# A change to a kernel

A Trainium2 kernel in raw Bass. Each change is traced through the code before it is run; then its result is given, and at the end why.

## The inputs

From the reference program:

~~~python
D_MODEL = 1024
BATCH = 1
SEQ = 256
DEPTH = 1
CHUNK = 64
D_CONV = 512
CONV_WIDTH = 31
N_HEADS = 8
HEAD_DIM = 64
D_ATTN = N_HEADS * HEAD_DIM
D_MIX = D_CONV + D_ATTN
Q_BLOCK = 128
D_FF = 2816
EPS = 1e-6
N_IN = 2 * D_CONV + 3 * D_ATTN + N_HEADS
DEPTH_2 = 2
PLE_DIM = 256
N_A_LAYERS = DEPTH_2 // 2
N_B_LAYERS = DEPTH_2 - N_A_LAYERS
GDN_HEADS = 8
GDN_HEAD_DIM = 128
GDN_WIDTH = GDN_HEADS * GDN_HEAD_DIM
CONV_WIDTH_2 = 4
GDN_CHUNK = 64
SB_HEADS = 8
SB_HEAD_DIM = 128
SB_WIDTH = SB_HEADS * SB_HEAD_DIM
SB_BLOCK = 128
FFN_HIDDEN = -(-8 * D_MODEL // (3 * 256)) * 256
_drawn_inputs = setup_inputs
def setup_inputs(seed=0):
    out = dict(first_inputs(seed))
    for name, value in second_inputs(seed + 1).items():
        if name != "x":
            out[name + "_2"] = value
    return out
def setup_inputs(seed=0):
    import zlib
    import numpy as np
    out = dict(_drawn_inputs(seed))
    spreads = {}
    factors = {'conv_ln_b': 4.036,
     'ffn2_norm': 3.006,
     'ln_mix_2': 3.091,
     'ln_ffn_2': 3.456,
     'ln_ple_2': 8.0,
     'gdn_norm_2': 5.851,
     'kv_norm_2': 5.529,
     'k_norm_2': 8.0,
     'sb_q_norm_2': 8.0}
    for name, (base, spread) in spreads.items():
        noise = np.random.default_rng([zlib.crc32(name.encode()), seed]).standard_normal(out[name].shape)
        drawn = base * np.exp(spread * noise) if base else spread * noise
        out[name] = __import__('jax').numpy.asarray(drawn.astype(out[name].dtype))
    for name, factor in factors.items():
        out[name] = (out[name] * factor).astype(out[name].dtype)
    return out
~~~

## The kernel

This version passes the check below. Parts that the changes do not touch are left out, as marked.

~~~python
from contextlib import ExitStack
import math
import concourse.bass as bass
from concourse import mybir
F32 = mybir.dt.float32
F32R = mybir.dt.float32r
ALU = mybir.AluOpType
ACT = mybir.ActivationFunctionType
AX_X = mybir.AxisListType.X
P = 128
EPS = 1e-6
BIG = 1e30
def build_program(nc, a, out):
    SEQ, D = a["x"].shape[1:]
    NT = SEQ // P
    KD = D // P
    KF = a["ffn1_w2"].shape[1] // P
    NBLK = KF // 2
    DC = a["conv_b"].shape[1]
    CT = DC // P
    TAPS = a["conv_w"].shape[1]
    PAD = TAPS - 1
# ... lines 23 to 25 left out
    HG = H2 // 4
    W4 = a["gdn_conv_2"].shape[1]
    PAD4 = W4 - 1
    QKV = 3 * H2
    PLE = a["p_2"].shape[3]
    RAW, SPLIT = 4, 3
    SLOT = 4 * 512
    slots, first = [], {}
    BESIDE = NBLK - 2
    def stream_gate_up(name, w, ple=None):
        first[name] = len(slots)
        v = w.rearrange("(k p) (g n) -> p k g n", p=P, g=2)
        for j in range(NBLK):
            if ple is not None and j == BESIDE:
                stream_wide(f"ple_p{ple}", a["ple_w_proj_2"][ple])
            for h in range(2):
                slots.append([(("k", k), v[:, 4 * h + k, :, j * 256:(j + 1) * 256]) for k in range(4)])
    def stream_blocks(name, w, blocks):
        first[name] = len(slots)
        v = w.rearrange("(k p) n -> p k n", p=P)
        for c in blocks:
            for h in range(2):
                slots.append([(("rows", 4), v[:, 4 * h:4 * h + 4, c * 512:(c + 1) * 512])])
    def stream_wide(name, w, pairs=None):
        first[name] = len(slots)
        v = w.rearrange("(k p) n -> p k n", p=P)
        for s in pairs or range(w.shape[0] // (2 * P)):
            slots.append([(("rows", 2), v[:, 2 * s:2 * s + 2, :])])
# ... lines 54 to 56 left out
    MIX_PAIRS = (2, 3, 0, 1)
# ... lines 58 to 72 left out
    NSLOT = len(slots)
    def up_slot(f, j):
        return first[f"up{f}"] + 2 * j + (1 if f >= 2 and j >= BESIDE else 0)
    WIDE = ["down0", "mix_out", "down1", "gdn_out", "down2", "ple_g0", "sb_out", "down3", "ple_g1"]
    wide_slots = {n: (KF if n[:4] == "down" else KD) // 2 for n in WIDE}
    NORM = [a["ffn1_norm"][0], a["mix_norm"][0], a["ffn2_norm"][0], a["final_norm"], a["ln_mix_2"][0],
            a["ln_ffn_2"][0], a["ln_ple_2"][0], a["kv_norm_2"], a["ln_mix_2"][1], a["ln_ffn_2"][1],
            a["ln_ple_2"][1]]
    FINAL = 3
    gain_before = {"up0": [0], "mix": [1], "up1": [2], "gdn": [3, 4], "up2": [5], "ple_p0": [6],
                   "kv": [7, 8], "up3": [9], "ple_p1": [10]}
    TURN = ["n0", "n1", "n2", "n4", "gdn", "n5", "n6", "n7", "n8", "sb", "n9", "n10"]
    turn_of_up = ["n0", "n2", "n5", "n9"]
    with ExitStack() as ctx:
        def sb(name, shape, dt=F32):
            return ctx.enter_context(nc.sbuf_tensor(name, shape, dt))
        made = {}
        def sem(name):
            if name not in made:
                made[name] = ctx.enter_context(nc.semaphore(name))
            return made[name]
        ONCE = {
# ... lines 95 to 99 left out
        def did(name):
            return sem(next(engine for engine, names in ONCE.items() if name in names))
        def once(name):
            engine, names = next((engine, names) for engine, names in ONCE.items() if name in names)
            return sem(engine), names.index(name) + 1
        bank = [ctx.enter_context(nc.psum_tensor(f"bank{i}", [P, 512], F32)) for i in range(8)]
# ... lines 106 to 108 left out
        X = sb("X", [P, NT, D])
        xs = sb("xs", [P, NT, D])
        with ExitStack() as lent:
            core_hi, core_lo = (lent.enter_context(nc.sbuf_tensor(n, [P, KD * SEQ], F32)) for n in ("core_hi", "core_lo"))
# ... lines 113 to 134 left out
        GDNG, KG, QG = range(3)
        def region(always, *turns):
            got = []
            with ExitStack() as phase:
                got += [phase.enter_context(nc.sbuf_tensor(n, s, d)) for n, s, d in always]
                for specs in turns:
                    with ExitStack() as turn:
                        got += [turn.enter_context(nc.sbuf_tensor(n, s, d)) for n, s, d in specs]
            return got
# ... lines 144 to 161 left out
        LNG, LNB, ONG = range(3)
# ... lines 163 to 179 left out
        def units(flat, n):
            return [flat[:, i * 512:(i + 1) * 512].rearrange("p (h c) -> p h c", h=4) for i in range(n)]
        flat = {name: x.rearrange("p a b -> p (a b)") for name, x in
                (("xs", xs[:]), ("u4", u4[:]), ("y4", y4[:]))}
        tu0, tu1, aq1, l1 = units(v_or_TU, 2 * HG), units(core_hi, 2 * HG), units(core_lo, 2 * HG), units(flat["xs"], HG)
        T, U = tu0[:HG] + tu1[:HG], tu0[HG:] + tu1[HG:]
        A_, QK = [AT[:, g] for g in range(HG)] + aq1[:HG], [QKT[:, g] for g in range(HG)] + aq1[HG:]
        Lm = units(flat["y4"], HG) + l1
        Y = [x[:, i * 256:(i + 1) * 256] for x in (flat["u4"], flat["xs"][:, HG * 512:]) for i in range(HG)]
        UNITS = NT * HG
        vn = sq4[:, 0:2, :].rearrange("p a t -> p (a t)").rearrange("p (h c) -> p h c", h=4)
        vne = sq4[:, 2:4, :].rearrange("p a t -> p (a t)").rearrange("p (h c) -> p h c", h=4)
        DG, DEC = (dg, vn), (dec, vne)
        r2, tq = dg, dec
        o2 = xs
        prod4 = S[:].rearrange("p h c -> p (h c)")[:, 0:3 * SEQ].rearrange("p (b t) -> p b t", b=3)
        G_, GL, ROWA, ROWQ, COL, CKS, CQS, CVN, BETA, TMP = range(10)
        raw_in = [sem(f"raw_in{i}") for i in range(RAW)]
        w_hi, w_lo, w_used = sem("w_hi"), sem("w_lo"), sem("w_used")
        def out_bank(t, h):
            return bank[(6, 7, 2, 3)[2 * t + h]]
        arrived, total = [], [0] * RAW
        for w, pieces in enumerate(slots):
            total[w % RAW] += 16 * len(pieces)
            arrived.append(total[w % RAW])
        def turn(name):
            return TURN.index(name)
        def turned_in(name, t):
            return 2 * [x for x in TURN if x != "sb"].index(name) + t + 1
        def nth(n, t):
            if n in (FINAL, FINAL + 1):
                return 2 * FINAL + 2 * t + n - FINAL + 1
            return 2 * (n - (n > 8)) + t + 1
        def last_group(name):
            return first[name] + wide_slots[name] - SPLIT
        N_LOADS = 12
        block = ctx.enter_context(nc.Block())
        @block.sync
        def _(sp):
            def load_consts():
                done = sem("consts_in")
                sp.dma_start(row_chan[:], a["conv_b"][0].rearrange("(c p) -> c p", p=P)).then_inc(done, 16)
                sp.dma_start(row_tap[:], a["conv_w"][0]).then_inc(done, 16)
                sp.dma_start(row_tap4[:], a["gdn_conv_2"][0]).then_inc(done, 16)
                sp.dma_start(attn_gain[:], a["out_norm_attn"][0].partition_broadcast(P)).then_inc(done, 16)
                sp.dma_start(forget_b[:], a["forget_b"][0].partition_broadcast(P)).then_inc(done, 16)
                sp.dma_start(a_log[:], a["gdn_a_log_2"][0].partition_broadcast(P)).then_inc(done, 16)
# ... lines 227 to 234 left out
            for w, pieces in enumerate(slots):
# ... lines 236 to 254 left out
                if w == first["mix"] + 8:
                    sp.wait_ge(w_used, first["mix"])
                    for i, name in enumerate(("conv_ln_g", "conv_ln_b", "out_norm_conv")):
                        sp.dma_start(ln_row[:, i, :], a[name][0].partition_broadcast(P)).then_inc(sem("m_rows"), 16)
                if w >= RAW:
                    sp.wait_ge(w_lo, w - RAW + 1)
                dst = raw[w % RAW]
                for (kind, k), src in pieces:
                    if kind == "rows":
                        view = dst[:].rearrange("p (k n) -> p k n", k=k)
                    else:
                        view = dst[:, k * 512:(k + 1) * 512].rearrange("p (g n) -> p g n", g=2)
                    sp.dma_start(view, src).then_inc(raw_in[w % RAW], 16)
            for t in range(NT):
                sp.wait_ge(sem("x_ready"), 2 * (len(WIDE) - 1) + t + 1)
                sp.dma_start(out[0, t * P:(t + 1) * P, :], X[:, t, :]).then_inc(sem("stored"), 16)
            sp.wait_ge(sem("stored"), 16 * NT)
        def wait_wide(eng, m, t):
            if t == 0:
                eng.wait_ge(sem("wide_mm0"), m + 1)
            else:
                eng.wait_ge(w_used, first[WIDE[m]] + wide_slots[WIDE[m]])
        def z_bank(h):
            return bank[(h + 2) % 8]
        @block.scalar
        def _(act):
            split_to = [0]
            steps = [0]
            def step(ins):
                steps[0] += 1
                ins.then_inc(sem("act_step"), 1)
                act.wait_ge(sem("act_step"), steps[0])
            def split(n):
                while split_to[0] < min(n, NSLOT):
                    w = split_to[0]
                    act.wait_ge(raw_in[w % RAW], arrived[w])
                    if w >= SPLIT:
                        act.wait_ge(w_used, w - SPLIT + 1)
                    act.activation(whi[w % SPLIT][:], raw[w % RAW][:], ACT.Copy).then_inc(w_hi, 1)
                    split_to[0] += 1
            def norm_sum(n, t, ready, value):
                act.wait_ge(ready, value)
                i = turn(f"n{max(n, 4) if n == FINAL else n}")
                if i:
                    act.wait_ge(sem("turn_T"), 4 * (i - 1) + 2 * t + 2)
                act.activation(xs[:, t, :], X[:, t, :], ACT.Square,
                               accum_out=sumsq[:, 2 * n + t:2 * n + t + 1]).then_inc(sem("norm_ss"), 1)
            def turn_hi(name, t, dst=None):
                dst = dst or xThi
                for b in range(2):
                    act.wait_ge(sem("turn_T"), 4 * turn(name) + 2 * t + b + 1)
                    act.activation(dst[:, 4 * b:4 * b + 4, t * P:(t + 1) * P],
                                   bank[4 + b][:].rearrange("p (k c) -> p k c", k=4),
                                   ACT.Copy).then_inc(sem("turn_hi"), 1)
            def norm(n, m, follows, dst=None, before=None):
                for t in range(NT):
                    if before:
                        before(t)
                    if m is None:
                        norm_sum(n, t, sem(f"x_in{t}"), 16)
                    elif n == FINAL + 1:
                        norm_sum(n, t, sem("final_x"), t + 1)
                    elif n != 8:
                        norm_sum(n, t, sem("x_ready"), 2 * m + t + 1)
                    if t == 0 and follows:
                        split(first[follows] + 1)
                    turn_hi(f"n{n}", t, dst)
                    if t == 0 and follows:
                        split(first[follows] + 2)
            def ffn(f):
                def hidden_hi(j):
                    act.wait_ge(sem("ffn_T"), NBLK * f + j + 1)
                    act.activation(hThi[:, 2 * j:2 * j + 2, :], bank[4 + j % 2][:].rearrange("p (k c) -> p k c", k=2),
                                   ACT.Copy).then_inc(sem("ffn_hi"), 1)
                for j in range(NBLK):
                    s = up_slot(f, j)
                    beside = f >= 2 and j == BESIDE
                    if f >= 2 and j == BESIDE - 2:
                        act.wait_ge(sem("p_T"), f - 1)
                        act.activation(pThi[:].rearrange("p k t -> p (k t)"), bank[6][:], ACT.Copy).then_inc(sem("p_hi"), 1)
                    if beside:
                        e = first[f"ple_p{f - 2}"]
                        split(e + SPLIT)
                        for t in range(NT):
                            act.wait_ge(*((sem("pp_mm0"), f - 1) if t == 0 else (w_used, e + 1)))
                            for h in range(2):
                                ins = act.activation(pp[:, t, h * 512:(h + 1) * 512], bank[6 + h][:], ACT.Copy)
# ... lines 342 to 345 left out
                    for t in range(NT):
                        if t == 0:
                            act.wait_ge(sem("ffn_mm0"), NBLK * f + j + 1)
                        else:
                            split(s + 1 + SPLIT)
                            act.wait_ge(w_used, s + 2)
                        if f or j >= 2:
                            act.wait_ge(sem("ffn_h"), 2 * (NBLK * f + j - 2) + t + 1)
                        act.activation(silu[:, j % 2, t, :], bank[2 * (j % 2) + t][:, 0:256],
                                       ACT.Silu).then_inc(sem("ffn_silu"), 1)
# ... lines 356 to 363 left out
            def mixer1():
                s = first["mix"]
                split(s + 1 + SPLIT)
                act.wait_ge(w_used, s + 2)
                for t in range(NT):
                    ins = act.activation(a_nat[:, t, :], bank[t][:], ACT.Copy)
                ins.then_inc(did("m_a"), 1)
                split(s + 3 + SPLIT)
                act.wait_ge(w_used, s + 4)
                for i in range(2):
                    ins = act.activation(gs[:, 2 * i:2 * i + 2, :].rearrange("p c t -> p (c t)"), bank[2 + i][:], ACT.Sigmoid)
# ... lines 375 to 379 left out
                split(s + 5 + SPLIT)
                act.wait_ge(w_used, s + 6)
                act.wait_ge(*once("m_zero_q"))
                for i in range(2):
# ... lines 384 to 390 left out
                split(s + 7 + SPLIT)
                act.wait_ge(w_used, s + 8)
                for i in range(2):
                    ins = act.activation(kT[:, 2 * i:2 * i + 2, :].rearrange("p c t -> p (c t)"), bank[i][:], ACT.Copy)
# ... lines 395 to 398 left out
                for h in range(H1 + 2):
# ... lines 400 to 408 left out
                    if h == 1:
                        split(s + 9 + SPLIT)
                        act.wait_ge(w_used, s + 10)
                        for t in range(NT):
                            ins = act.activation(v1[:, t, :], bank[2 + t][:], ACT.Copy)
# ... lines 414 to 447 left out
            def mixer2():
# ... lines 449 to 454 left out
                for b in range(2):
                    split(s + 2 * b + 1 + SPLIT)
                    act.wait_ge(w_used, s + 2 * b + 2)
                    for t in range(NT):
                        ins = act.activation(sg[:, t, b * 512:(b + 1) * 512], bank[2 * b + t][:], ACT.Silu)
# ... lines 460 to 462 left out
                for b in range(6):
                    split(s + 2 * b + 1 + SPLIT)
                    if b == 5:
# ... lines 466 to 471 left out
                        for g in range(HG):
                            act.wait_ge(sem("g_kn"), g + 1)
                            act.activation(knat[:, 4 * g:4 * g + 4, :].rearrange("p h c -> p (h c)"), bank[4 + g][:], ACT.Copy)\
                                .then_inc(sem("g_knat"), 1)
                    act.wait_ge(w_used, s + 2 * b + 2)
                    if b:
                        act.wait_ge(sem("g_conv"), 3 * W4 * b)
# ... lines 479 to 517 left out
                def head_squares(t):
                    if t:
                        act.wait_ge(sem("g_oss"), t)
                        act.wait_ge(sem("r_o1"), HG)
                    else:
                        act.wait_ge(sem("r_o_in"), HG)
                    act.activation(bv[:, 0, :], o2[:, t, :], ACT.Square).then_inc(sem("g_osq"), 1)
# ... lines 525 to 539 left out
            def embed(i, m_before, n):
                norm(n, m_before, f"ple_g{i}")
                m = WIDE.index(f"ple_g{i}")
                split(last_group(f"ple_g{i}") + SPLIT)
                def gate(t):
                    wait_wide(act, m, t)
                    for h in range(2):
                        ins = act.activation(gate_s[:, t, h * 512:(h + 1) * 512], out_bank(t, h)[:], ACT.Sigmoid)
                    ins.then_inc(sem("gate_s"), 1)
                return gate
            def mixer3(gate):
                s = first["kv"]
                def evacuate(b, dst):
                    for t in range(NT):
                        ins = act.activation(dst[:, t, (b % 2) * 512:(b % 2 + 1) * 512], bank[2 * (b % 2 if b < 4 else 0) + t][:],
                                             ACT.Copy)
                    ins.then_inc(sem("s_kqv"), 1)
                def squares(i):
                    for t in range(NT):
                        if 2 * i + t:
                            act.wait_ge(sem("s_kss"), 2 * i + t)
                        act.wait_ge(sem("s_kqv"), 2 * i + 2)
                        act.activation(sq_s[:], kn[:, t, :], ACT.Square).then_inc(sem("s_sq"), 1)
                def turned_heads(i, dst):
                    for t in range(NT):
                        for b in range(2):
                            act.wait_ge(sem("s_kT"), 4 * i + 2 * t + b + 1)
                            act.activation(dst[:, 4 * b:4 * b + 4, t * P:(t + 1) * P],
                                           bank[4 + b][:].rearrange("p (k c) -> p k c", k=4), ACT.Copy).then_inc(sem("s_kT_in"), 1)
                def exp_abs(heads):
                    for h in heads:
                        act.wait_ge(sem("sb_z"), h + 1)
                        act.activation(sab[:, h, :], z_bank(h)[:, 0:384], ACT.Abs).then_inc(sem("sb_abs"), 1)
                    for h in heads:
                        act.wait_ge(sem("sb_abs"), h + 1)
                        act.activation(sab[:, h, :], sab[:, h, :], ACT.Exp, scale=-1.0).then_inc(sem("sb_exp"), 1)
                def ln(heads):
                    for h in heads:
                        act.wait_ge(sem("sb_exp"), h + 1)
                        act.activation(sab[:, h, :], sab[:, h, :], ACT.Ln, bias=1.0).then_inc(sem("sb_ln"), 1)
                def weights(heads):
                    for h in heads:
                        act.wait_ge(sem("sb_sfx"), h + 1)
                        act.activation(sab[:, h, :], z_bank(h)[:, 0:384], ACT.Exp).then_inc(sem("sb_w"), 1)
# ... lines 584 to 594 left out
                split(s + 5 + SPLIT)
                act.wait_ge(w_used, s + 6)
                act.wait_ge(sem("s_rows"), 2)
                evacuate(2, kn)
                split(s + 7 + SPLIT)
                act.wait_ge(w_used, s + 8)
                evacuate(3, kn)
                turned_heads(0, skT)
                split(s + 8 + SPLIT)
                squares(1)
                split(s + 9 + SPLIT)
                act.wait_ge(w_used, s + 10)
                evacuate(4, vs)
                split(s + 10 + SPLIT)
# ... lines 609 to 611 left out
                split(s + 11 + SPLIT)
                act.wait_ge(w_used, s + 12)
                evacuate(5, vs)
                split(s + 12 + SPLIT)
# ... lines 616 to 648 left out
        def y4_free(b):
            return (sem("g_sq"), b) if b <= 4 else (sem("g_v"), b - 4)
        @block.gpsimd
        def _(pool):
            steps = [0]
            def step(ins):
                steps[0] += 1
                ins.then_inc(sem("pool_step"), 1)
                pool.wait_ge(sem("pool_step"), steps[0])
            def select(ap, cmp, fill, base, pattern, by_partition):
                return pool.affine_select(out=ap, in_=ap, compare_op=cmp, fill=fill, base=base, pattern=pattern,
                                          channel_multiplier=by_partition)
            sums, added = [0], []
            def taps(prod, dst, src, n, weight, bias=None):
                def product(k):
                    q = len(added)
                    if q >= 3:
                        pool.wait_ge(sem("pool_sum"), added[q - 3])
                    pool.tensor_tensor(prod[:, q % 3, :], src(k), weight(k).broadcast_to([P, SEQ]), ALU.mult)\
                        .then_inc(sem("pool_prod"), 1)
                    added.append(base + k + 1)
# ... lines 670 to 691 left out
            def root(dst, mean, sums, width, names, value):
                pool.wait_ge(sem(names[0]), value)
                step(pool.tensor_scalar(mean, sums, 1.0 / width, EPS, ALU.mult, ALU.add))
                pool.tensor_tensor(dst, mean, half[:, 0:sums.shape[-1]], ALU.pow).then_inc(sem(names[1]), 1)
            def norm(n, tiles=range(NT)):
                for t in tiles:
                    c = slice(2 * n + t, 2 * n + t + 1)
                    root(rstd[:, c], meansq[:, c], sumsq[:, c], D, ("norm_ss", "norm_rstd"), nth(n, t))
            def mixer1():
                norm(1)
                pool.wait_ge(w_used, first["mix"])
                pool.memset(u[:, :, 0:PAD], 0.0).then_inc(did("m_zero_u"), 1)
                pool.memset(qz[:], 0.0).then_inc(did("m_zero_q"), 1)
# ... lines 705 to 713 left out
            def mixer2():
                for t in range(NT):
                    norm(FINAL, (t,))
                    norm(FINAL + 1, (t,))
                pool.wait_ge(w_used, first["gdn"])
                pool.memset(u4[:, :, 0:PAD4], 0.0).then_inc(did("g_zero"), 1)
                pool.memset(maskT[:], 0.0)
# ... lines 721 to 730 left out
                def diagonal(n):
                    q, i = n // 2, n % 2
                    t, g = q // HG, q % HG
                    pool.tensor_tensor(DG[i][:], ident[:].unsqueeze(1).broadcast_to([P, 4, P]),
                                       vec[:, ROWA + i, t, 4 * g:4 * g + 4].unsqueeze(2).broadcast_to([P, 4, P]),
                                       ALU.mult).then_inc(sem("g_dg"), 1)
# ... lines 737 to 761 left out
            def mixer3():
                norm(7)
                pool.wait_ge(w_used, first["kv"])
                pool.memset(smask[:], 1.0)
                pool.memset(sbig[:], 0.0)
# ... lines 767 to 785 left out
        def _(dve):
            split_to = [0]
            steps = [0]
            def step(ins):
                steps[0] += 1
                ins.then_inc(sem("dve_step"), 1)
                dve.wait_ge(sem("dve_step"), steps[0])
            def split(n):
                while split_to[0] < min(n, NSLOT):
                    w = split_to[0]
                    dve.wait_ge(w_hi, w + 1)
                    dve.tensor_tensor(wlo[w % SPLIT][:], raw[w % RAW][:], whi[w % SPLIT][:].bitcast(F32),
                                      ALU.subtract).then_inc(w_lo, 1)
                    split_to[0] += 1
            def norm_scale(n, t):
                if n == 8:
                    dve.wait_ge(sem("turn_T"), 4 * turn("n7") + 2 * t + 2)
                else:
                    dve.wait_ge(sem("norm_rstd"), nth(n, t))
                c = 2 * (7 if n == 8 else n) + t
                dve.wait_ge(sem(f"gain_in{n % 2}"), 16 * (n // 2 + 1))
                dst = X if n == FINAL else xs
                dve.scalar_tensor_tensor(out=dst[:, t, :], in0=X[:, t, :], scalar=rstd[:, c:c + 1],
                                         in1=gain[n % 2][:], op0=ALU.mult, op1=ALU.mult)\
                   .then_inc(sem("final_x" if n == FINAL else "turn_in"), 1)
            def turn_lo(name, t, hi=None, lo=None):
                hi, lo = hi or xThi, lo or xTlo
                for b in range(2):
                    dve.wait_ge(sem("turn_hi"), 4 * turn(name) + 2 * t + b + 1)
                    part = (slice(None), slice(4 * b, 4 * b + 4), slice(t * P, (t + 1) * P))
                    dve.tensor_tensor(lo[part], bank[4 + b][:].rearrange("p (k c) -> p k c", k=4),
                                      hi[part].bitcast(F32), ALU.subtract).then_inc(sem("turn_lo"), 1)
            def norm(n, follows, hi=None, lo=None, before=None):
                for t in range(NT):
                    if t and n in (4, 7):
                        split(first[follows] + 2)
                    if before:
                        before(t)
                    if t and follows:
                        split(first[follows] + 2)
                    norm_scale(n, t)
                    if t == 0 and follows:
                        split(first[follows] + 1)
                    turn_lo(f"n{n}", t, hi, lo)
            def residual(name, scale):
                m = WIDE.index(name)
                def add(t):
                    wait_wide(dve, m, t)
                    for h in range(2):
                        ins = dve.scalar_tensor_tensor(
                            out=X[:, t, h * 512:(h + 1) * 512], in0=out_bank(t, h)[:], scalar=scale,
                            in1=X[:, t, h * 512:(h + 1) * 512], op0=ALU.mult, op1=ALU.add)
                    ins.then_inc(sem("x_ready"), 1)
                split(last_group(name) + SPLIT)
                return add
            def ffn(f):
                def hidden_lo(j):
                    dve.wait_ge(sem("ffn_hi"), NBLK * f + j + 1)
                    dve.tensor_tensor(hTlo[:, 2 * j:2 * j + 2, :], bank[4 + j % 2][:].rearrange("p (k c) -> p k c", k=2),
                                      hThi[:, 2 * j:2 * j + 2, :].bitcast(F32), ALU.subtract).then_inc(sem("ffn_lo"), 1)
                for j in range(NBLK):
# ... lines 847 to 855 left out
                    for t in range(NT):
                        if t:
                            split(s + 1 + SPLIT)
                        dve.wait_ge(sem("ffn_silu"), 2 * (NBLK * f + j) + t + 1)
                        if f or j >= 2:
                            dve.wait_ge(sem("ffn_T"), NBLK * f + j - 1)
                        dve.tensor_tensor(hnat[:, j % 2, t, :], silu[:, j % 2, t, :],
                                          bank[2 * (j % 2) + t][:, 256:512], ALU.mult).then_inc(sem("ffn_h"), 1)
                    split(s + 2 + SPLIT)
                    if j and not (f >= 2 and j == BESIDE):
# ... lines 866 to 870 left out
            def setup():
                dve.wait_ge(*once("setup_T"))
                dve.tensor_copy(chan[:], bank[7][:, 0:CT])
                dve.tensor_copy(tap[:].rearrange("p c k -> p (c k)"), bank[7][:, 16:16 + CT * TAPS])
                dve.tensor_copy(tap4[:].rearrange("p c k -> p (c k)"), bank[7][:, 160:160 + QKV * W4]).then_inc(did("m_tap"), 1)
                dve.wait_ge(*once("narrow_hi"))
                dve.tensor_tensor(narrow_lo[:], narrow[:], narrow_hi[:].bitcast(F32), ALU.subtract).then_inc(did("narrow_lo"), 1)
            def mixer1():
                s = first["mix"]
                taps = [0]
                def convolve(n):
                    for k in range(taps[0], min(taps[0] + n, TAPS)):
                        for c in range(CT):
                            src = u[:, c, k:k + SEQ]
                            if k == 0:
                                ins = dve.tensor_scalar(y[:, c, :], src, tap[:, c, k:k + 1], chan[:, c:c + 1], ALU.mult, ALU.add)
                            else:
                                dve.wait_ge(sem("c_conv"), CT * (k - 1) + c + 1)
                                ins = dve.scalar_tensor_tensor(out=y[:, c, :], in0=src, scalar=tap[:, c, k:k + 1],
                                                               in1=y[:, c, :], op0=ALU.mult, op1=ALU.add)
                            ins.then_inc(sem("c_conv"), 1)
                    taps[0] = min(taps[0] + n, TAPS)
# ... lines 893 to 939 left out
                for t in range(NT):
                    dve.wait_ge(sem("c_sum"), t + 1)
                    dve.tensor_scalar(c_nmean[:, t:t + 1], c_sums[:, t:t + 1], -1.0 / DC, None, ALU.mult).then_inc(sem("c_nm"), 1)
                dve.wait_ge(sem("m_rows"), 48)
                for t in range(NT):
# ... lines 945 to 964 left out
            def by_head(v, t, g):
                return vec[:, v, t, 4 * g:4 * g + 4].unsqueeze(2).broadcast_to([P, 4, P])
# ... lines 967 to 1021 left out
                def masked(n):
                    dve.wait_ge(sem("g_row"), n + 1)
                    if n >= 2:
                        dve.wait_ge(sem("g_AQ"), n - 1)
                    dve.tensor_tensor(DEC[n % 2][:], bank[n % 4][:].rearrange("p (h c) -> p h c", h=4),
                                      maskT[:].unsqueeze(1).broadcast_to([P, 4, P]), ALU.add).then_inc(sem("g_decm"), 1)
# ... lines 1028 to 1042 left out
                def level_mask(l):
                    for q in range(HG):
                        if l == 1:
                            dve.wait_ge(sem("i_one"), q + 1)
                        elif l:
                            dve.wait_ge(sem("i_Y"), UNITS * (l - 2) + q + 1)
                        dve.tensor_tensor(Lm[q], A_[q], lvl[:, l:l + 1, :].broadcast_to([P, 4, P]), ALU.mult)\
                           .then_inc(sem("i_L0"), 1)
# ... lines 1051 to 1071 left out
                def head_sums(t):
                    dve.wait_ge(sem("g_osq"), t + 1)
                    dve.tensor_reduce(oss[:, t, :], bv[:, 0, :].rearrange("p (h c) -> p h c", h=H2), AX_X, ALU.add)\
                       .then_inc(sem("g_oss"), 1)
                def gated(t):
                    dve.wait_ge(sem("g_ors"), t + 1)
                    v = o2[:, t, :].rearrange("p (h c) -> p h c", h=H2)
                    step(dve.tensor_tensor(v, v, ors[:, t, :].unsqueeze(2).broadcast_to([P, H2, P]), ALU.mult))
                    dve.tensor_tensor(o2[:, t, :], o2[:, t, :], sg[:, t, :], ALU.mult).then_inc(sem("turn_in"), 1)
# ... lines 1081 to 1108 left out
            def embed(i, n):
                add = residual(f"down{2 + i}", 1.0)
                norm(n, f"ple_g{i}", before=add)
                split(last_group(f"ple_g{i}") + SPLIT)
                def add_gated(t):
                    dve.wait_ge(sem("gate_s"), 2 * i + t + 1)
                    dve.wait_ge(sem("pp_in"), 2 * i + t + 1)
                    step(dve.tensor_tensor(gate_s[:, t, :], gate_s[:, t, :], pp[:, t, :], ALU.mult))
                    dve.tensor_tensor(X[:, t, :], X[:, t, :], gate_s[:, t, :], ALU.add).then_inc(sem("x_ready"), 1)
                return add_gated
            def head_norm(i, t, g_):
                dve.wait_ge(sem("s_krs"), 2 * i + t + 1)
                v = kn[:, t, :].rearrange("p (h c) -> p h c", h=H2)
                w = xs[:, t, :].rearrange("p (h c) -> p h c", h=H2)
                if i:
                    dve.wait_ge(sem("s_kT"), 4)
                else:
                    dve.wait_ge(sem("turn_T"), 4 * turn("n8") + 4)
                step(dve.tensor_tensor(w, v, krs[:, i, t, :].unsqueeze(2).broadcast_to([P, H2, P]), ALU.mult))
                dve.tensor_tensor(w, w, head_gain[:, g_:g_ + 1, :].broadcast_to([P, H2, P]), ALU.mult).then_inc(sem("s_rows"), 1)
            def mixer3(add):
                s = first["kv"]
                def head_sums(i):
                    for t in range(NT):
                        dve.wait_ge(sem("s_sq"), 2 * i + t + 1)
                        dve.tensor_reduce(kss[:, i, t, :], sq_s[:].rearrange("p (h c) -> p h c", h=H2), AX_X, ALU.add)\
                           .then_inc(sem("s_kss"), 1)
                def softplus(heads):
                    for h in heads:
                        dve.wait_ge(sem("sb_ln"), h + 1)
                        step(dve.scalar_tensor_tensor(out=sab[:, h, :], in0=z_bank(h)[:, 0:384], scalar=0.0,
                                                      in1=sab[:, h, :], op0=ALU.max, op1=ALU.add))
                        dve.tensor_tensor(sab[:, h, :], sab[:, h, :], smask[:], ALU.mult).then_inc(sem("sb_sp"), 1)
# ... lines 1142 to 1145 left out
                head_sums(0)
                dve.tensor_scalar(head_gain[:, QG, :], head_gain[:, QG, :], P ** -0.5, None, ALU.mult).then_inc(did("s_qg"), 1)
                for t in range(NT):
                    head_norm(0, t, KG)
# ... lines 1150 to 1170 left out
            def final_norm(t):
                add(t)
                norm_scale(FINAL, t)
            norm(4, "gdn", before=final_norm)
            mixer2()
            add = residual("gdn_out", 1.0)
            norm(5, "up2", before=add)
            ffn(2)
            add = embed(0, 6)
            mixer3(add)
            add = residual("sb_out", 1.0)
            norm(9, "up3", before=add)
            ffn(3)
            add = embed(1, 10)
            for t in range(NT):
                add(t)
        @block.tensor
        def _(pe):
            xT, hT, pT, xT2 = (xThi, xTlo), (hThi, hTlo), (pThi, pTlo), (xThi2, xTlo2)
            def passes(psum, lhs, rhs, start, stop):
                pe.matmul(psum, lhs[0], rhs[0], start=start, stop=False, skip_group_check=True)
                pe.matmul(psum, lhs[0], rhs[1], start=False, stop=False, skip_group_check=True)
                return pe.matmul(psum, lhs[1], rhs[0], start=False, stop=stop, skip_group_check=True)
            def ring(w):
                return whi[w % SPLIT], wlo[w % SPLIT]
            def rows(w, t, src, k0, nk, psums, begins, ends):
                for k in range(nk):
                    for c, psum in enumerate(psums):
                        at = (k * len(psums) + c) * 512
                        ins = passes(psum[:], [x[:, k0 + k, t * P:(t + 1) * P] for x in src],
                                     [x[:, at:at + 512] for x in ring(w)], begins and k == 0, ends and k == nk - 1)
                return ins
            def turn_T(name, t, wait=None):
                pe.wait_ge(*(wait or (sem("turn_in"), turned_in(name, t))))
                for b in range(2):
                    before = 4 * turn(name) + 2 * t + b - 1
                    if before > 0:
                        pe.wait_ge(sem("turn_lo"), before)
                    for k in range(4):
                        ins = pe.transpose(bank[4 + b][:, k * P:(k + 1) * P],
                                           xs[:, t, (4 * b + k) * P:(4 * b + k + 1) * P], ident[:])
                    ins.then_inc(sem("turn_T"), 1)
            def turned(name, t):
                pe.wait_ge(sem("turn_lo"), 4 * turn(name) + 2 * t + 2)
            def wide(name, src, ready=None, middle=None, pairs=None, order=None, k_ready=None, ready_t=None):
                s, n = first[name], wide_slots[name]
                order = order or [(i, t) for i in range(n - SPLIT) for t in range(NT)] + \
                    [(i, t) for t in range(NT) for i in range(n - SPLIT, n)]
                for i, t in order:
                    if t == 0:
                        pe.wait_ge(w_lo, s + i + 1)
                        if ready:
                            ready(i)
# ... lines 1224 to 1231 left out
                    if t == NT - 1:
                        ins.then_inc(w_used, 1)
                    elif i == n - 1:
                        ins.then_inc(sem("wide_mm0"), 1)
            def block_rows(s, src, banks, k_ready=None, tilewise=False, done0=None, free=None):
                order = [(h, t) for h in range(2) for t in range(NT)]
                if tilewise:
                    order.sort(key=lambda x: x[1])
                seen = set()
                for h, t in order:
                    if h == 0 and k_ready:
                        k_ready(t)
                    if h not in seen:
                        pe.wait_ge(w_lo, s + h + 1)
                        seen.add(h)
                    if h == 0 and free:
                        free(t)
                    ins = rows(s + h, t, src, 4 * h, 4, [banks[t]], h == 0, h == 1)
                    if h == 1 and t == 0 and done0:
                        ins.then_inc(sem(done0), 1)
                    if t == NT - 1:
                        ins.then_inc(w_used, 1)
            def block_cols(s, src, banks, k_ready=None):
                tiles = [slice(0, SEQ)] if k_ready is None else [slice(t * P, (t + 1) * P) for t in range(NT)]
                for t, tok in enumerate(tiles):
                    for h in range(2):
                        if h == 0 and k_ready:
                            k_ready(t)
                        if t == 0:
                            pe.wait_ge(w_lo, s + h + 1)
                        for k in range(4):
                            for c in range(4):
# ... lines 1264 to 1269 left out
                        if t == len(tiles) - 1:
                            ins.then_inc(w_used, 1)
            def narrow_rows(psum, c0, n, src):
                for t in range(NT):
                    for k in range(KD):
                        ins = passes(psum[:, t * n:(t + 1) * n], [x[:, k, t * P:(t + 1) * P] for x in src],
                                     [x[:, k, c0:c0 + n] for x in (narrow_hi, narrow_lo)], t == 0 and k == 0, k == KD - 1)
                return ins
            def tile_ready(name):
                def ready(t):
                    if t:
                        turn_T(name, t)
                    turned(name, t)
                return ready
            def ffn(f):
                def hidden_T(j):
                    pe.wait_ge(sem("ffn_h"), 2 * (NBLK * f + j) + 2)
                    if j >= 2:
                        pe.wait_ge(sem("ffn_lo"), NBLK * f + j - 1)
                    for k in range(2):
                        for t in range(NT):
                            ins = pe.transpose(bank[4 + j % 2][:, k * SEQ + t * P:k * SEQ + (t + 1) * P],
                                               hnat[:, j % 2, t, k * P:(k + 1) * P], ident[:])
                    ins.then_inc(sem("ffn_T"), 1)
                name = turn_of_up[f]
                for j in range(NBLK):
                    if f >= 2 and j == BESIDE:
                        ple_product(f - 2, lambda: hidden_T(j - 1))
                    block_rows(up_slot(f, j), xT, [bank[2 * (j % 2) + t] for t in range(NT)],
                               k_ready=tile_ready(name) if j == 0 else None, tilewise=j == 0, done0="ffn_mm0",
                               free=(lambda t: pe.wait_ge(sem("ffn_h"), 2 * (NBLK * f + j - 2) + t + 1)) if j >= 2 else None)
                    if j and not (f >= 2 and j == BESIDE):
                        hidden_T(j - 1)
                    if f >= 2 and j == BESIDE - 3:
                        p_turn(f - 2)
                    if f == 0 and j == 2:
                        setup()
                def ready(i):
                    if i == 1:
                        hidden_T(NBLK - 1)
                    if i == 0:
                        if f == 0:
                            pe.wait_ge(*once("m_tap"))
                        pe.wait_ge(sem("ffn_h"), 2 * (NBLK * f + NBLK - 2) + 2)
                    pe.wait_ge(sem("ffn_lo"), NBLK * f + i + 1)
                return ready
            def setup():
                pe.wait_ge(sem("consts_in"), 16 * N_LOADS)
                pe.transpose(bank[7][:, 0:CT], row_chan[:], ident[0:CT, 0:CT])
                for c in range(CT):
                    pe.transpose(bank[7][:, 16 + c * TAPS:16 + (c + 1) * TAPS], row_tap[:, c * P:(c + 1) * P],
                                 ident[0:TAPS, 0:TAPS])
                for c in range(QKV):
                    ins = pe.transpose(bank[7][:, 160 + c * W4:160 + (c + 1) * W4], row_tap4[:, c * P:(c + 1) * P],
                                       ident[0:W4, 0:W4])
                ins.then_inc(did("setup_T"), 1)
            def mixer1():
# ... lines 1327 to 1336 left out
                pe.wait_ge(*once("narrow_lo"))
                narrow_rows(bank[6], 0, H1, xT).then_inc(did("m_fl"), 1)
                block_cols(s + 4, xT, [bank[4], bank[5]])
                pe.wait_ge(*once("m_lf"))
# ... lines 1341 to 1349 left out
                def scores(h):
                    if h >= 2:
                        pe.wait_ge(sem("at_exp"), h - 1)
                    S_ = bank[h % 2]
# ... lines 1354 to 1401 left out
                def conv_T():
                    for t in range(NT):
                        pe.wait_ge(sem("c_in"), t + 1)
                        for k in range(4):
                            ins = pe.transpose(bank[t][:, k * P:(k + 1) * P], y_nat[:, t, k * P:(k + 1) * P], ident[:])
                        ins.then_inc(sem("c_outT"), 1)
                def ready(i, t):
                    if i < 2:
                        pe.wait_ge(sem("a_lo"), t + 1)
                    elif i == 2:
                        if t == 0:
                            conv_T()
                        pe.wait_ge(sem("c_lo"), t + 1)
                return ready
            def mixer2():
                s = first["gdn"]
                def squares(b):
                    pe.wait_ge(sem("g_sq"), b + 1)
                    for c in range(4):
                        for t in range(NT):
                            col = t * 2 * H2 + 4 * b + c
                            ins = pe.matmul(bank[6][:, col:col + 1], sq4[:, c, t * P:(t + 1) * P], ones[:, 0:1], start=True, stop=True)
                    ins.then_inc(sem("g_ss"), 1)
                for b in range(2):
                    block_rows(s + 2 * b, xT, [bank[2 * b], bank[2 * b + 1]], k_ready=tile_ready("n4") if b == 0 else None,
                               tilewise=b == 0)
                    if b == 0:
                        narrow_rows(bank[7], H1, 2 * H2, xT).then_inc(did("g_ab"), 1)
                pe.wait_ge(*once("g_g"))
                for t in range(NT):
# ... lines 1432 to 1468 left out
                pe.wait_ge(sem("g_AQ"), 2 * UNITS)
                def transposed(l, src):
                    for q in range(UNITS):
                        pe.wait_ge(*((sem("i_one"), q + 1) if l == 0 else (sem("i_T"), UNITS * (l - 1) + q + 1)))
                        for h in range(4):
                            ins = pe.transpose(bank[4 + q][:, h * P:(h + 1) * P], src[q][:, h, :], ident[:])
                        ins.then_inc(sem("i_TT"), 1)
# ... lines 1476 to 1502 left out
                for t in range(NT):
# ... lines 1504 to 1506 left out
                    for g in range(HG):
# ... lines 1508 to 1528 left out
                        if n:
                            pe.wait_ge(*((sem("r_o1"), g) if t and g else (sem("r_o_in"), n)))
                        for h in range(4):
                            ins = pe.matmul(bank[2][:, h * P:(h + 1) * P], QK[n][:, h, :], vn[:, h, :], start=True, stop=True)
# ... lines 1533 to 1541 left out
            def gdn_ready(t):
                turn_T("gdn", t)
                turned("gdn", t)
            def p_turn(i):
                pe.wait_ge(sem("p_in"), 32 * (i + 1))
                for k in range(2):
                    for t in range(NT):
                        ins = pe.transpose(bank[6][:, k * SEQ + t * P:k * SEQ + (t + 1) * P], p_in[:, t, k * P:(k + 1) * P], ident[:])
                ins.then_inc(sem("p_T"), 1)
            def ple_product(i, between):
                s = first[f"ple_p{i}"]
                pe.wait_ge(sem("p_lo"), i + 1)
                pe.wait_ge(w_lo, s + 1)
                for t in range(NT):
                    if t:
                        between()
                        pe.wait_ge(sem("pp_in"), 2 * i + 1)
                    ins = rows(s, t, pT, 0, 2, [bank[6], bank[7]], True, True)
                    ins.then_inc(sem("pp_mm0") if t == 0 else w_used, 1)
            MIX_ORDER = [(0, 0), (0, 1), (1, 0), (1, 1), (2, 0), (3, 0), (2, 1), (3, 1)]
            GATE_ORDER = [(0, 0), (1, 0), (0, 1), (2, 0), (3, 0), (1, 1), (2, 1), (3, 1)]
            def mixer3():
                s = first["kv"]
                def head_turn(i):
                    for t in range(NT):
                        pe.wait_ge(sem("s_rows"), 2 * i + t + 1)
                        for b in range(2):
                            if i == 0 and t == 0:
                                pe.wait_ge(sem("turn_lo"), 4 * turn("n8") + 4)
                            if 4 * i + 2 * t + b - 1 > 0:
                                pe.wait_ge(sem("s_kT_in"), 4 * i + 2 * t + b - 1)
                            for k in range(4):
                                ins = pe.transpose(bank[4 + b][:, k * P:(k + 1) * P], xs[:, t, (4 * b + k) * P:(4 * b + k + 1) * P],
                                                   ident[:])
                            ins.then_inc(sem("s_kT"), 1)
                def scores(heads):
                    for h in heads:
                        z = z_bank(h)
                        pe.matmul(z[:, 0:SEQ], skT[:, h, 0:P], sqT[:, h, :], start=True, stop=False, skip_group_check=True)
                        pe.matmul(z[:, SEQ:384], skT[:, h, P:], sqT[:, h, P:], start=False, stop=False, skip_group_check=True)\
                          .then_inc(sem("sb_z"), 1)
                def suffix(h):
                    z, sp_ = z_bank(h), sab[:, h, :]
                    pe.wait_ge(sem("sb_sp"), h + 1)
                    pe.matmul(z[:, 0:SEQ], neg_tri[:], sp_[:, 0:SEQ], start=False, stop=False, skip_group_check=True)
                    pe.matmul(z[:, P:SEQ], neg_one[:], sp_[:, SEQ:], start=False, stop=True, skip_group_check=True)
                    pe.matmul(z[:, SEQ:384], neg_tri[:], sp_[:, SEQ:], start=False, stop=False, skip_group_check=True)
                    pe.matmul(z[:, 0:P], ident[:], sbig[:], start=False, stop=True, skip_group_check=True)
                    pe.matmul(z[:, SEQ:384], ident[:], sbig[:], start=False, stop=True, skip_group_check=True)\
                      .then_inc(sem("sb_sfx"), 1)
                def output(h):
                    pe.wait_ge(sem("sb_w"), h + 1 + (h % 2 == 0))
                    o, c = z_bank(h - h % 2), (h % 2) * SEQ
                    v = [vs[:, t, h * P:(h + 1) * P] for t in range(NT)]
                    pe.matmul(o[:, c:c + P], sab[:, h, 0:P], v[0], start=True, stop=True)
                    pe.matmul(o[:, c + P:c + SEQ], sab[:, h, P:SEQ], v[0], start=True, stop=False)
                    pe.matmul(o[:, c + P:c + SEQ], sab[:, h, SEQ:], v[1], start=False, stop=True).then_inc(sem("sb_pv"), 1)
# ... lines 1599 to 1626 left out
                def ready(i):
                    if i == 0:
                        for t in range(NT):
                            turned("sb", t)
                return ready
            def next_turn(name):
                return lambda: turn_T(name, 0)
# ... lines 1634 to 1645 left out
_INS = ["x", "ffn1_norm", "ffn1_w13", "ffn1_w2", "mix_norm", "w_in", "conv_w", "conv_b", "conv_ln_g", "conv_ln_b",
# ... lines 1647 to 1650 left out
def kernel(**inputs):
# ... lines 1652 to 1657 left out
    for name in _INS:
        v = _np.ascontiguousarray(inputs[name])
        arrays[f"in_{name}_dram"] = v
        args[name] = nc.dram_tensor(f"in_{name}_dram", v.shape, _mybir.dt.from_np(v.dtype), kind="ExternalInput").ap()
    out = nc.dram_tensor("out_0_dram", (1, 256, 1024), _mybir.dt.float32, kind="ExternalOutput").ap()
# ... lines 1663 to 1666 left out
~~~

## The check

Each version is built for the chip and then run in the instruction-level simulator with its race detector on. The run must end, and the outputs must be finite and agree with the reference within bounds. A version can fail by a data race, a semaphore race, a deadlock, NaN or inf, wrong values, a read of memory that it has not written, or a refusal by the build. The simulator fills memory that was never written with NaN and refuses most reads of bytes that still belong to an earlier tile. The race detector takes semaphore waits and drains, with what follows from them, as order. Queue order serves between TensorE's matmuls and transposes, except in the row-tile case below; on another engine it does not order a compute instruction's write after an earlier compute instruction's read, whatever the distance. It also counts as data races, when nothing orders them, two engines on one PSUM bank and 32-partition quadrant, reads included; two matmuls from different row tiles of one tiling mode into one bank and quadrant; and two Pool instructions in which different Q7 cores both read or both write the same 16 partitions, the cores being counted from each operand's start partition. A wait on an engine's compute instruction covers its earlier compute instructions. Most reads of SBUF or PSUM bytes last written under another tensor's name are refused, padding included.

## Change 1, to the kernel above

~~~diff
--- before.py
+++ after.py
@@ -1193,8 +1193,8 @@
                 return pe.matmul(psum, lhs[1], rhs[0], start=False, stop=stop, skip_group_check=True)
             def ring(w):
                 return whi[w % SPLIT], wlo[w % SPLIT]
-            def rows(w, t, src, k0, nk, psums, begins, ends):
-                for k in range(nk):
+            def rows(w, t, src, k0, nk, psums, begins, ends, only=None):
+                for k in only or range(nk):
                     for c, psum in enumerate(psums):
                         at = (k * len(psums) + c) * 512
                         ins = passes(psum[:], [x[:, k0 + k, t * P:(t + 1) * P] for x in src],
@@ -1291,14 +1291,35 @@
                             ins = pe.transpose(bank[4 + j % 2][:, k * SEQ + t * P:k * SEQ + (t + 1) * P],
                                                hnat[:, j % 2, t, k * P:(k + 1) * P], ident[:])
                     ins.then_inc(sem("ffn_T"), 1)
-                name = turn_of_up[f]
-                for j in range(NBLK):
+                def first_blocks():
+                    s, name = up_slot(f, 0), turn_of_up[f]
+                    def part(i, t):
+                        if t == 0:
+                            pe.wait_ge(w_lo, s + i + 1)
+                        for k in range(4):
+                            if (i, t, k) == (2, 0, 3):
+                                turn_T(name, 1)
+                            ins = rows(s + i, t, xT, 4 * (i % 2), 4, [bank[2 * (i // 2) + t]], i % 2 == 0, i % 2 == 1, (k,))
+                        if t:
+                            ins.then_inc(w_used, 1)
+                        elif i % 2:
+                            ins.then_inc(sem("ffn_mm0"), 1)
+                    turned(name, 0)
+                    for i in range(3):
+                        part(i, 0)
+                    turned(name, 1)
+                    for i in range(3):
+                        part(i, 1)
+                    part(3, 0)
+                    part(3, 1)
+                    hidden_T(0)
+                first_blocks()
+                for j in range(2, NBLK):
                     if f >= 2 and j == BESIDE:
                         ple_product(f - 2, lambda: hidden_T(j - 1))
                     block_rows(up_slot(f, j), xT, [bank[2 * (j % 2) + t] for t in range(NT)],
-                               k_ready=tile_ready(name) if j == 0 else None, tilewise=j == 0, done0="ffn_mm0",
-                               free=(lambda t: pe.wait_ge(sem("ffn_h"), 2 * (NBLK * f + j - 2) + t + 1)) if j >= 2 else None)
-                    if j and not (f >= 2 and j == BESIDE):
+                               done0="ffn_mm0", free=lambda t: pe.wait_ge(sem("ffn_h"), 2 * (NBLK * f + j - 2) + t + 1))
+                    if not (f >= 2 and j == BESIDE):
                         hidden_T(j - 1)
                     if f >= 2 and j == BESIDE - 3:
                         p_turn(f - 2)
~~~

### Trace

1. The hunks, in order.
 - `rows(... only=None)` loops `for k in only or range(nk)`. It touches the operand index `at`, the `k0 + k` slice of `src`, and the start and stop flags.
 - `ffn(f)` on TensorE gains `first_blocks()`, which replaces `block_rows` for j = 0 and j = 1. It touches slots s..s+3, banks 0 to 5, `w_lo`, `w_used`, `ffn_mm0`, `turn_in`, `turn_T`, `turn_lo`, `ffn_h` and `ffn_T`.
 - The loop now runs `range(2, NBLK)`, with `free` always given and `k_ready`/`tilewise` dropped.

2. `rows`. With `only=(k,)`, k is 0, 1, 2, 3 in turn and there is one psum, so `at = k * 512`, which is the old value. `begins and k == 0` fires once and `ends and k == nk - 1` fires once at k = 3. Other callers pass None and get `range(nk)`. The result `ins` is the last pass. This hunk computes what it did before.

3. Coverage of `part(i, t)`. `s = up_slot(f, 0)`. i = 0, 1 are the two halves of block 0 (banks 0 and 1) and i = 2, 3 those of block 1 (banks 2 and 3).
 - `4 * (i % 2)` gives k0 = 0, 4, 0, 4, and start falls at i = 0 and 2. Slot s+i matches `stream_gate_up`, which appends two slots per j.
 - With `BESIDE = NBLK - 2` = 9 (D_FF 2816 gives KF = 22, NBLK = 11), no ple slot comes between j = 0 and j = 1. The sums are complete.

4. Counts. `w_used` rises in part(0,1), part(1,1), part(2,1), part(3,1): four increments, in slot order. `ffn_mm0` rises at part(1,0) and part(3,0): two increments, for j = 0 and 1. `ffn_T` gets `hidden_T(0)` in `first_blocks`, and the old loop called `hidden_T(0)` after block 1. The counts agree with the earlier code.

5. What must have been split when? In `first_blocks` TensorE issues: `turned(name, 0)`; part(0,0), waiting `w_lo` >= s+1; part(1,0), waiting s+2; part(2,0), waiting s+3. Inside part(2,0), at (2,0,3), comes `turn_T(name, 1)`. So the transpose of token tile 1 now sits behind `w_lo` >= s+3. Before, `tile_ready` reached `turn_T(name, 1)` after the two t = 0 halves, behind s+2 only. Question: can slot s+2 be split before tile 1 is transposed?

6. ScalarE side, `norm(n, m, follows, ...)`.
 - At t = 0 it runs `norm_sum`, `split(first[follows] + 1)`, `turn_hi` of tile 0, then `split(first[follows] + 2)`. That makes `w_hi` reach s+2 when follows names the up projection, i.e. slots s and s+1.
 - At t = 1 it runs `norm_sum`, then `turn_hi`, which waits `turn_T` >= 4*turn+3 for b = 0.
 - Nothing between them splits slot s+2; `before` comes ahead of that and its callers are partly left out. In the printed body slot s+2 is converted only after `turn_hi` of tile 1 returns, and the next printed split is in `ffn`.

7. VectorE side, the printed call `norm(5, "up2", before=add)`.
 - At t = 0: `add(0)`, `norm_scale(5, 0)`, `split(first["up2"] + 1)`, `turn_lo("n5", 0)`.
 - At t = 1: `add(1)`, `split(first["up2"] + 2)`, `norm_scale(5, 1)`, and then `turn_lo("n5", 1)`, which waits `turn_hi` >= 4*turn+3.
 - `w_lo` is therefore s+2 when VectorE stops there. Only `ffn(2)`, after `norm` returns, splits further.

8. Could an earlier split already have passed s+2? `residual("gdn_out")` calls `split(last_group(name) + SPLIT)`, which is `first["gdn_out"] + wide_slots`, the end of that stream. Moreover ScalarE may convert slot s+2 only with `w_used` >= (s+2) - 3 + 1 = s, that is, after every slot before s was consumed, and its own queue is in step 6. The stream order lines are partly left out, but a bound of s at that residual fits the next stream beginning there.

9. The cycle with numbers, f = 0, s = 0, turn 0, taking the calls for n0 to follow "up0" as the names in `turn_of_up` suggest (the call lines are left out).
 - TensorE waits `w_lo` >= 3 before part(2,0).
 - VectorE has made `w_lo` = 2 and waits `turn_hi` >= 3.
 - ScalarE has made `w_hi` = 2 and `turn_hi` = 2, and waits `turn_T` >= 3.
 - `turn_T` is 2 and its third increment is in `turn_T(name, 1)`, queued on TensorE behind the wait for 3. Queues issue in order, so no engine moves. For f = 2 the VectorE lines of step 7 alone close the same ring.

10. Could the sync engine break it? Slot 2 is loaded freely, since `w >= RAW` fails for w = 2. Its arrival does not help, as the conversion is a ScalarE instruction placed after the waiting `turn_hi`. GpSimd only supplies `norm_rstd`. The ring stays closed.

11. PSUM of block 1. `out_bank(1, h)` is bank 2 or 3, read by VectorE in `add(1)`. part(2,0) writes bank 2 with k = 0..2 before `turn_T(name, 1)`, whose `turn_in` wait is what would follow `add(1)`. For f >= 1 that would be a collision candidate: the Trainium skill says two engines on one bank and quadrant are an error. Its reach depends on the `w_lo` >= s+3 wait, which never passes here, and f = 0 has no preceding wide residual. It ranks later.

12. Loop from j = 2. `free(t)` at j = 2 waits `ffn_h` >= 2*NBLK*f + t + 1, the old value. `hidden_T(1)` follows block 2. The `ple_product` branch at j = 9 and `p_turn` at j = 6 are unchanged. `hidden_T(0)` writes bank 4 after both `turned` waits, so `turn_lo` has emptied it. No fault in this part.

13. Weighing. Values, flags and counts are sound. The decisive place is the transpose of tile 1 moved behind the third slot while ScalarE and VectorE split only two slots before they want that transpose. It is independent of timing and should be met at the first feed-forward, before any bank 2 overlap. The forecast is a deadlock among TensorE, ScalarE and VectorE; the left-out call lines for n0 leave a small doubt, but the printed `up2` path gives the same stop.

Verdict before the run: it deadlocks (chance of passing: 4 in 100).

### Result

The version deadlocked.

~~~text
DeadlockException: Deadlock detected!
simulate(): machine quiescent with 47 timeline(s) still parked — deadlock:
  core 0 I-2338: parked on SemWait { wait: SyncWait { sync_type: semaphore, id: 119, ant_name: Some("norm_ss"), wait_mode: sem_ge_imm, wait_value: Some(3), wait_reg: None }, receive_overhead_ns: 35 }
  core 0 I-2691: parked on SemWait { wait: SyncWait { sync_type: semaphore, id: 121, ant_name: Some("turn_hi"), wait_mode: sem_ge_imm, wait_value: Some(3), wait_reg: None }, receive_overhead_ns: 7 }
[cut]
~~~

## Trying a fix

Steps 5 to 9 found this ring. The `turn_hi` >= 3 line is VectorE's `turn_lo` for n0's tile 1; `norm_ss` >= 3 is GpSimd's `nth(1, 0)`, a bystander. Both splitters must supply a feed-forward's third slot before tile 1 turns, VectorE only after `before(1)` empties bank 2.

~~~diff
--- before.py
+++ after.py
@@ -321,5 +321,5 @@
                     turn_hi(f"n{n}", t, dst)
                     if t == 0 and follows:
-                        split(first[follows] + 2)
+                        split(first[follows] + (3 if follows[:2] == "up" else 2))
             def ffn(f):
                 def hidden_hi(j):
@@ -823,5 +823,5 @@
                         before(t)
                     if t and follows:
-                        split(first[follows] + 2)
+                        split(first[follows] + (3 if follows[:2] == "up" else 2))
                     norm_scale(n, t)
                     if t == 0 and follows:
~~~

`w_lo` now reaches s+3 before either engine needs tile 1's transpose. ScalarE's extra wait, `w_used` >= s, needs only the preceding wide product to end, and the three-slot ring holds s to s+2. VectorE's third split follows `add(1)`, so the `w_lo` wait also orders the bank 2 write after that read. The counts stay. The left-out norm calls likely pass the up names; they and the left-out load order are the remaining risk. Chance of passing: 85 in 100.

The patched version passed the check.

The run bears out the cause and the guess that the left-out norm calls, n0's included, pass the up names; the patched version was not run on a chip. It cures the ring and keeps the change whole. ScalarE's third split also waits on `raw_in[w % RAW]`, which the try does not name. Calling `turn_T(name, 1)` before the third slot's `w_lo` wait is another place, at the cost of the new order. No run tested either hunk alone.

## Why change 1 failed

The rule comes from the code: each engine's queue holds an instruction behind an unmet wait, so what fills a slot may not wait on work queued behind that slot's own wait. Before the change, `tile_ready` put `turn_T(name, 1)` behind two slots, the number that both `norm` functions split before they stop.

A chip would hang too: the Trainium skill's page "Debugging Trainium Hangs" lists unsatisfiable semaphore waits as a cause (not run).

The trace in hindsight. The forecast was right. Step 5 asked the deciding question, and steps 6, 7 and 9 closed the ring.

Steps 8 and 9 leaned on left-out lines: the stream order and the n0 calls. The deadlock and the pass of the patched version settle the n0 doubt.

Step 11's bank 2 candidate was never reached in the failing version. On the printed `up2` and `up3` paths it was no hazard there either: VectorE's split of the third slot came only after `norm` returned, by step 7. In the patched version that split still follows `before(t)`, here `add(1)`, so `w_lo` >= s+3 covers the reads of banks 2 and 3. The `up1` call is left out.

To carry over. When a transpose or other producer is moved behind a later slot's wait on TensorE, check that the engines filling that slot do so before they themselves wait on that transpose, for each caller including the first.
